# A change to a kernel

A Trainium2 kernel in raw Bass. Each change is traced through the code before it is run; then its result is given, and at the end why.

## The inputs

From the reference program:

~~~python
D_MODEL = 1024
BATCH = 1
SEQ = 1024
DEPTH = 1
DEC_BATCH = 1
DEC_SEQ = 32
PAST_LEN = 256
CHUNK = 64
HEAD_DIM = 64
N_HEADS_FOX = D_MODEL // (2 * HEAD_DIM)
N_HEADS_SWA = D_MODEL // (2 * HEAD_DIM)
N_KV_SWA = 2
GQA_GROUP = N_HEADS_SWA // N_KV_SWA
WINDOW = 128
WIN_CHUNKS = WINDOW // CHUNK
BAND = (WIN_CHUNKS + 1) * CHUNK
Q_BLOCK = 128
NUM_BUCKETS = 32
MAX_DISTANCE = 128
D_FOX = N_HEADS_FOX * HEAD_DIM
D_SWA_Q = N_HEADS_SWA * HEAD_DIM
D_SWA_KV = N_KV_SWA * HEAD_DIM
D_MIX = D_FOX + D_SWA_Q
N_IN = 3 * D_FOX + N_HEADS_FOX + D_SWA_Q + 2 * D_SWA_KV
SPLIT_POINTS = (D_FOX, 2 * D_FOX, 3 * D_FOX, 3 * D_FOX + N_HEADS_FOX,
                3 * D_FOX + N_HEADS_FOX + D_SWA_Q,
                3 * D_FOX + N_HEADS_FOX + D_SWA_Q + D_SWA_KV)
D_FF = -(-8 * D_MODEL // (3 * 256)) * 256
ATTN_SCALE = HEAD_DIM ** -0.5
RMS_EPS = 1e-6
FORGET_BIAS_MEAN = 2.0
NEG_INF = -1e30
kernel_name = "hymba_fox_swa_streaming_step"
_drawn_inputs = setup_inputs
def setup_inputs(seed: int = 0) -> dict:
    key = jax.random.key(seed)
    ks = jax.random.split(key, 20)
    nrm = lambda k, shape, scale: jax.random.normal(k, shape, jnp.float32) * scale
    swa_len = min(WINDOW, PAST_LEN)
    return {
        "x_prompt": nrm(ks[0], (BATCH, SEQ, D_MODEL), 1.0),
        "x_sample": nrm(ks[1], (DEC_BATCH, DEC_SEQ, D_MODEL), 1.0),
        "cache_fox_k": nrm(ks[2], (DEPTH, DEC_BATCH, PAST_LEN, N_HEADS_FOX, HEAD_DIM), 1.0),
        "cache_fox_v": nrm(ks[3], (DEPTH, DEC_BATCH, PAST_LEN, N_HEADS_FOX, HEAD_DIM), 1.0),
        "cache_fox_logf": jax.nn.log_sigmoid(FORGET_BIAS_MEAN + nrm(ks[4], (DEPTH, DEC_BATCH, PAST_LEN, N_HEADS_FOX), 1.0)),
        "cache_swa_k": nrm(ks[5], (DEPTH, DEC_BATCH, swa_len, N_KV_SWA, HEAD_DIM), 1.0),
        "cache_swa_v": nrm(ks[6], (DEPTH, DEC_BATCH, swa_len, N_KV_SWA, HEAD_DIM), 1.0),
        "rel_bias": nrm(ks[7], (NUM_BUCKETS, N_HEADS_SWA), 0.5),
        "g_attn": 1.0 + nrm(ks[8], (DEPTH, D_MODEL), 0.02),
        "w_in": nrm(ks[9], (DEPTH, D_MODEL, N_IN), D_MODEL ** -0.5),
        "b_forget": FORGET_BIAS_MEAN + nrm(ks[10], (DEPTH, N_HEADS_FOX), 0.1),
        "sinks": nrm(ks[11], (DEPTH, N_HEADS_SWA), 0.5),
        "g_out_a": 1.0 + nrm(ks[12], (DEPTH, D_FOX), 0.02),
        "g_out_b": 1.0 + nrm(ks[13], (DEPTH, D_SWA_Q), 0.02),
        "w_out": nrm(ks[14], (DEPTH, D_MIX, D_MODEL), D_MIX ** -0.5),
        "g_ffn": 1.0 + nrm(ks[15], (DEPTH, D_MODEL), 0.02),
        "w_gate": nrm(ks[16], (DEPTH, D_MODEL, D_FF), D_MODEL ** -0.5),
        "w_up": nrm(ks[17], (DEPTH, D_MODEL, D_FF), D_MODEL ** -0.5),
        "w_down": nrm(ks[18], (DEPTH, D_FF, D_MODEL), D_FF ** -0.5),
        "g_final": 1.0 + nrm(ks[19], (D_MODEL,), 0.02),
    }
def setup_inputs(seed=0):
    import zlib
    import numpy as np
    out = dict(_drawn_inputs(seed))
    spreads = {}
    factors = {'sinks': 8.0, 'g_out_a': 5.353, 'g_out_b': 5.293, 'g_ffn': 5.109, 'g_final': 2.833}
    for name, (base, spread) in spreads.items():
        noise = np.random.default_rng([zlib.crc32(name.encode()), seed]).standard_normal(out[name].shape)
        drawn = base * np.exp(spread * noise) if base else spread * noise
        out[name] = __import__('jax').numpy.asarray(drawn.astype(out[name].dtype))
    for name, factor in factors.items():
        out[name] = (out[name] * factor).astype(out[name].dtype)
    return out
~~~

## The kernel

This version passes the check below. Parts that the changes do not touch are left out, as marked.

~~~python
import numpy as np
from contextlib import ExitStack
import concourse.bass as bass
from concourse import mybir
F32 = mybir.dt.float32
F32R = mybir.dt.float32r
BF16 = mybir.dt.bfloat16
ALU = mybir.AluOpType
ACT = mybir.ActivationFunctionType
P = 128
D = 1024
KB = D // P
SEQ = 1024
DEC = 32
TOK = SEQ + DEC
TILES = 9
# ... lines 17 to 34 left out
def rows_of(t):
    return P if t < TILES - 1 else DEC
W_SK, W_SV, W_SQ = 0, 1, 2
def w_fox(i, x):
    return 6 + 3 * i + x
NW = 6 + 3 * PAIRS
SPLIT_F = 0
SPLIT_OUT = 1 + NW
SPLIT_FFN = SPLIT_OUT + KB
WU = [(half, t) for half in range(2) for t in range(TILES)]
NWU = len(WU)
# ... lines 46 to 52 left out
FCH = ((0, 512), (512, 512), (SEQ, DEC))
# ... lines 54 to 63 left out
FU = make_fox()
NFU = len(FU)
# ... lines 66 to 71 left out
LEAD = 9
# ... lines 73 to 82 left out
FILL_X = {v: 5 for v in range(-LEAD, 0)}
FILL_X.update(enumerate((3, 2, 3, 2, 3, 3, 3, 3, 3, 2, 3, 2, 3, 2, 2)))
for _i in range(1, PAIRS - 1):
    FILL_X.update((NFU * _i + _j, _n) for _j, _n in enumerate((5, 5, 5, 6, 6, 5, 4, 4, 4, 4, 4, 5, 5, 5, 5)))
INPUT_STEPS = {4: 3, 5: 4, 6: 1, 7: 2, 8: 3}
FORGET_STEPS = {3: (0, 0, 6), 4: (0, 6, 8), 6: (1, 0, 4), 7: (1, 4, 8)}
FILL_O = {v: 4 + (v >= NX - 7) for v in range(NX - 13, NX)}
FILL_O.update({NX: 6, NX + 1: 7})
OUT_K = (4, 5, 6, 7, 0, 1, 2, 3)
# ... lines 92 to 100 stand in the diff
    def add(place, kind, *args):
        at.setdefault(place, []).append((kind, args))
    def task(place, kind, *args):
        n = len(tasks)
        tasks.append((kind, args))
        if place[0] == "x" and place[1] < 0:
# ... lines 107 to 109 left out
        held.append((("task", n), (b,)))
        add(place, "task", n)
    def minima(place, kind, *args):
        held.append(((kind, *args), (0, 1)))
        add(place, kind, *args)
    def project(place, steps):
# ... lines 116 to 160 left out
    def turned(place):
        i, kind, t0, count = pending[0]
# ... lines 163 to 183 left out
    for v in range(-LEAD, NX + 2):
# ... lines 185 to 208 left out
        if j == 5 and 0 <= v < NX:
            task(("x", v, 3), "amx", i, 2)
        for i_, at_, part_, a_ in VALUES_AT:
            if at_ == v and part_ == 3:
                task(("x", v, part_), "fv", i_, *a_)
        if v > NX - NFU:
            rows_turned(("x", v, 3), min(v - (NX - NFU), TILES + 1))
        if j == 3 and 0 <= v < NX:
            task(("x", v, 4), "amx", i, 1)
# ... lines 218 to 220 left out
PLAN, TASKS, HELD = make_schedule()
NT = len(TASKS)
T_OF = {(_kind, *_a): _n for _n, (_kind, _a) in enumerate(TASKS)}
BANK_OF, BEFORE = {}, {}
for _k, (_item, _banks) in enumerate(HELD):
# ... lines 226 to 233 stand in the diff
    return sum(kind in BY_DVE for kind, _ in TASKS[:n + 1])
def rows_out(n):
    return sum(kind == "fv" for kind, _ in TASKS[:n + 1])
def bank_free(item):
    waits = []
    for p in BEFORE[item]:
        if p is None:
            continue
        if p[0] == "mw":
            waits.append(("w_ttr", 4 * (p[1] + 1)))
        elif p[0] == "mx":
            waits.append(("x_ttr", 2 * (NSEG * p[1] + p[2] + 1)))
        else:
            kind = TASKS[p[1]][0]
            if kind == "fv":
                waits.append(("fv_out", rows_out(p[1])))
                continue
            if kind in BY_ACT:
                waits.append(("ev_act", act_done(p[1])))
            if kind in BY_DVE:
                waits.append(("ev_dve", dve_done(p[1])))
    return sorted(set(waits))
ALL_ACT, ALL_DVE, ALL_LO = act_done(NT - 1), dve_done(NT - 1), lo_done(3 * NW - 1)
STORES = [n for n, (kind, a) in enumerate(TASKS) if kind in ("sk", "fk", "fv") or (kind == "sv" and a[0] >= 4)]
def plan(*place):
    return PLAN.get(place, [])
# ... lines 260 to 272 left out
def build(nc, x_p, x_s, ck_fox, cv_fox, cl_fox, ck_swa, cv_swa, rel_bias, g_attn, w_in, b_forget, sinks,
# ... lines 274 to 288 left out
    with ExitStack() as ctx:
# ... lines 290 to 298 left out
        (ident, tri, mask_l0, mask_l1, mask_r0, mask_r1, small, lft, negc, minus, clog), at = lay(
            1184,
            ("ident", [P, P], F32), ("tri", [P, P], BF16),
            ("mask_l0", [P, P], BF16), ("mask_l1", [P, P], BF16), ("mask_r0", [P, P], BF16), ("mask_r1", [P, P], BF16),
            ("small", [P, 224], F32), ("lft", [P, TILES, NH], F32), ("negc", [P, 11, NH], F32),
            ("minus", [P, P], F32R), ("clog", [P, 2, NH], F32))
# ... lines 305 to 307 left out
        raw2d = [r[:].rearrange("p k m -> p (k m)") for r in raw]
# ... lines 309 to 317 left out
        (bias, bias_t), spw_at = lay(end, ("bias", [P, NH, 2 * P], F32), ("bias_t", [P, 2, 2, 4, P], F32))
# ... lines 319 to 328 left out
        (vw_hi, vw_lo), end = lay(outs_at + 4 * D, ("vw_hi", [P, 11, 3, HD], F32R), ("vw_lo", [P, 11, 3, HD], F32R))
# ... lines 330 to 333 left out
        (wo_hi, wo_lo), _ = lay(reg1, ("wo_hi", [P, KB, D], F32R), ("wo_lo", [P, KB, D], F32R))
# ... lines 335 to 341 left out
        (kvt, outb0, outb1, cache_k, cache_v), end = lay(
            end, ("kvt", [P, TOK], F32), ("outb0", [P, 4, P], F32), ("outb1", [P, 4, P], F32),
            ("cache_k", [P, 2, P], F32), ("cache_v", [P, 2, P], F32))
        outb = (outb0, outb1)
# ... lines 346 to 403 left out
        gw_col = small[:, 206:206 + KB]
        ssb_col, rtb_col, rib_col = ss_col[:, 9:18], rt_col[:, 9:18], ri_col[:, 9:18]
        ps = ctx.enter_context(nc.psum_tensor("ps", [P, 8, 512], F32))
        def bank(b, n=512):
            return ps[:, b, 0:n]
# ... lines 409 to 415 stand in the diff
            x_s x_e x_pl x_m x_ttr x_tm x_pv x_ot x_den x_og ones
            o_in0 o_in1 o_in2 o_in3 o_in4 o_in5 o_in6 o_in7 o_in8
            ob_in0 ob_in1 b_sq b_ms b_rt b_ri xb_in0 xb_in1 x1_out0 x1_out1 op_mm op_ev
            c_xin0 c_xin1 c_sq1 c_ms1 c_rt1 c_ri1 c_t1 c_hi1 c_lo1 c_op c_h2 c_sq2 c_ms2 c_rt2 c_ri2
            c_xn2 c_t2 c_t3 c_hi3 c_lo3
            waited g_mm g_sg g_mul g_hi g_lo d_mm d_y e_t e_sq e_ms e_rt e_ri e_y st_y0 st_y1""".split()
        S = {n: ctx.enter_context(nc.semaphore(n)) for n in names}
# ... lines 423 to 450 left out
        def _(pe):
# ... lines 452 to 466 left out
            def fill(x, k0, k1):
                w, c = divmod(x, 3)
                if k0 == 0:
                    pe.wait_ge(S["cw_lo"], w + 2)
                    if x >= 2:
                        pe.wait_ge(S["pr_act"], x - 1)
                        pe.wait_ge(S["pr_dve"], lo_done(x - 2))
# ... lines 474 to 476 left out
            def task(n):
# ... lines 478 to 492 left out
                elif kind in ("fk", "fv"):
                    i, t0, count = a
# ... lines 495 to 506 left out
                elif kind == "negc":
                    pe.wait_ge(S["f_c"], 3)
                    for blk in range(11):
                        k0, rows = (blk * P, rows_of(blk)) if blk < TILES else (TOK + (blk - 9) * P, P)
# ... lines 511 to 529 left out
                elif kind == "tb":
                    t = a[0] % TILES
                    m = rows_of(t)
                    if a[0] < TILES:
                        src, landed, count = rows_b(t)
# ... lines 535 to 584 left out
            def window_values(u):
# ... lines 586 to 594 left out
                for kv in range(2):
                    out = ps[:, 6 + kv, 0:2 * m]
                    for w in range(WB0[u], WB0[u + 1]):
                        _, rows, vb, _ = window(w)[3]
# ... lines 599 to 602 left out
            def fox_minima(i, g):
                t, k0, nk, mask, _ = SEGS[g]
                m = rows_of(t)
                pe.wait_ge(S["pr_act"], 3 * w_fox(i, 1) + chunk_of(t) + 1)
                if t == 8:
                    pe.wait_ge(S["ev_act"], act_done(T_OF["fc", i]))
# ... lines 609 to 625 left out
            def fox_scores(v):
                i, j = v // NFU, v % NFU
                c, _, k0, rows, q0, n, masked, first, _ = FU[j]
                q = slice(q0, q0 + n)
                b = 2
                if v == 0:
                    pe.wait_ge(S["w_add"], 2 * WB0[NWU])
                else:
                    pe.wait_ge(S["x_e"], 2 * v)
                if first:
                    pe.wait_ge(S["pr_act"], 3 * w_fox(i, 1) + 3)
                    pe.wait_ge(S["pr_dve"], lo_done(3 * w_fox(i, 1) + 2))
                if c == 2 and first:
                    pe.wait_ge(S["ev_act"], act_done(T_OF["fc", i]))
                    pe.wait_ge(S["ev_dve"], dve_done(T_OF["fc", i]))
# ... lines 641 to 645 left out
                if masked:
                    for x in range(2 if rows == P else 1):
                        for h in range(2):
                            hs = slice(h * HD, (h + 1) * HD)
                            pe.matmul(ps[0:rows, b + h, 0:rows], mask_l[x][hs, 0:rows], mask_r[x][hs, 0:rows],
                                      start=False, stop=False)
                if first:
                    pe.wait_ge(S["ev_act"], act_done(T_OF["amx", i, c]))
                for h in range(2):
                    hs = slice(h * HD, (h + 1) * HD)
                    pe.matmul(ps[0:rows, b + h, 0:n], minus[hs, 0:rows], am_x[i % 2][hs, q],
                              start=False, stop=True).then_inc(S["x_s"], 1)
            def fox_values(v):
                i, j = v // NFU, v % NFU
                c, vb, _, rows, q0, n, _, first, last = FU[j]
                at = q0 - FCH[c][0]
# ... lines 662 to 674 stand in the diff
                    vh, vl = (x[0:rows, vb, h:h + 2, :].rearrange("p s d -> p (s d)") for x in (vw_hi, vw_lo))
                    xh, xl = (x[2 * (v % 2) + h][0:rows, 0:n] for x in (ph_x, pl_x))
                    product(ps[:, 6 + h, at:at + n], vh, vl, xh, xl, first, last).then_inc(S["x_pv"], 1)
            def out_steps(t, half, k0, k1):
                m = rows_of(t)
                if k0 == 0:
                    pe.wait_ge(S["ev_dve"], dve_done(T_OF["tb", t]))
                    if t == 0:
                        pe.wait_ge(S["cw_lo"], SPLIT_OUT + 4)
                        pe.wait_ge(S["pr_act"], 3 * NW)
                        pe.wait_ge(S["pr_dve"], ALL_LO)
# ... lines 686 to 695 left out
            def forget(c, k0=0, k1=KB):
                if k0 == 0:
                    pe.wait_ge(S["a_lo"], 2 * tiles_of(c))
                    if c == 0:
                        pe.wait_ge(S["cw_lo"], SPLIT_F + 1)
# ... lines 701 to 704 left out
            def items(*place):
                for kind, a in plan(*place):
                    if kind == "fill":
                        fill(*a)
                    elif kind == "task":
                        task(*a)
                    elif kind == "op":
                        out_steps(*a)
                    elif kind == "mw":
                        window_minima(*a)
                    else:
                        fox_minima(*a)
# ... lines 717 to 870 left out
            def last_down(q, par):
                pe.wait_ge(S["g_lo"], 6 * q + 6)
                pe.wait_ge(S["cw_lo"], at_ffn(q, 5))
# ... lines 874 to 887 left out
        def _(act):
            def split_hi(slot_in, landed, src, dst, free=()):
# ... lines 890 to 892 left out
                act.activation(dst, src, ACT.Copy).then_inc(S["cw_hi"], 1)
# ... lines 894 to 896 left out
            def out_weights_hi(k):
                act.wait_ge(S[f"raw_in{k % 3}"], 16 * raw_in_out(k))
                if k == 0:
                    act.wait_ge(S["pr_pe"], 3 * NW)
                    act.wait_ge(S["gw_in"], 32)
                act.activation(wo_hi[:, k, :], raw2d[k % 3], ACT.Copy, scale=gw_col[:, OUT_K[k]:OUT_K[k] + 1])\
                   .then_inc(S["cw_hi"], 1)
            def columns_hi(t, banks, done_t, t_count, hi, tok, done, free=()):
                m = rows_of(t)
                for j in range(2):
# ... lines 907 to 909 left out
                            act.wait_ge(S[name], value)
                    act.activation(hi[:, 4 * j:4 * j + 4, tok:tok + m],
                                   bank(banks[j], 4 * m).rearrange("p (k m) -> p k m", k=4), ACT.Copy).then_inc(S[done], 1)
            def store_free(n):
                o = STORES.index(n)
# ... lines 915 to 921 stand in the diff
                c0, cn = CHUNKS[c]
                cols, b = slice(c0, c0 + cn), x % 2
                act.wait_ge(S["pr_pe"], x + 1)
                if w == W_SK:
                    if c == 2:
                        act.activation(kvt[:, cols], bank(b, cn), ACT.Copy)
                    act.activation(ks_hi[:, cols], bank(b, cn), ACT.Copy).then_inc(S["pr_act"], 1)
                elif w == W_SV:
                    act.wait_ge(S["g_pe"], T_OF["sk", 8] + 1)
                    act.activation(kvt[:, cols], bank(b, cn), ACT.Copy).then_inc(S["pr_act"], 1)
                elif w < 6:
                    act.activation(qw_hi[(w - W_SQ) // 2][:, (w - W_SQ) % 2, cols], bank(b, cn), ACT.Copy,
                                   scale=-SCALE).then_inc(S["pr_act"], 1)
                else:
                    i, part = (w - 6) // 3, (w - 6) % 3
                    if c == 0 and part == 0:
                        if i < 2:
                            act.wait_ge(S["w_s"], 2 * WB0[TILES * (i + 1)])
                        else:
                            act.wait_ge(S["x_s"], 2 * NFU * (i - 1))
                        act.wait_ge(S["g_pe"], (T_OF["fv", i - 1, 8, 1] if i else T_OF["sv", 8, 1]) + 1)
                    if c == 0 and part == 2:
                        act.wait_ge(S["g_pe"], T_OF["fk", i, 8, 1] + 1)
                    if part == 0:
                        act.activation(k_hi[i % 2][:, cols], bank(b, cn), ACT.Copy)
                        act.activation(kvt[:, cols], bank(b, cn), ACT.Copy).then_inc(S["pr_act"], 1)
                    elif part == 1:
                        act.activation(q_hi[i % 2][:, cols], bank(b, cn), ACT.Copy, scale=-SCALE).then_inc(S["pr_act"], 1)
                    else:
                        act.activation(kvt[:, cols], bank(b, cn), ACT.Copy).then_inc(S["pr_act"], 1)
# ... lines 952 to 958 stand in the diff
                    m = rows_of(a[0])
                    act.activation(store_free(n)[0:m, 0, :], ps[0:m, b, 0:P], ACT.Copy).then_inc(S["ev_act"], 1)
                elif kind == "ck":
                    act.activation(ks_hi[:, TOK:TOK + WIN], bank(b, P), ACT.Copy)
                    act.activation(vs_hi[:, 9, 0:3:2, :], win_v[:].rearrange("p (h d) -> p h d", h=2), ACT.Copy)\
                       .then_inc(S["ev_act"], 1)
                elif kind == "sv":
                    t0, count = a
                    m = rows_of(t0)
                    if t0 >= 4:
                        x = count - 1
                        act.activation(store_free(n)[0:m, 0, :], ps[0:m, b, x * P:(x + 1) * P], ACT.Copy)
                    act.activation(vs_hi[0:m, t0:t0 + count, 0:3:2, :],
                                   ps[0:m, b, 0:count * P].rearrange("p (n h d) -> p n h d", n=count, h=2), ACT.Copy)\
                       .then_inc(S["ev_act"], 1)
                elif kind == "bias":
                    tbl, kv = a
                    act.activation(bias_t[:, tbl, kv, :, :].rearrange("p i q -> p (i q)"), bank(b), ACT.Copy)\
                       .then_inc(S["ev_act"], 1)
                elif kind == "amw":
# ... lines 979 to 981 left out
                    act.activation(am_w[u % 3][:, 0:2 * m], bank(b, 2 * m), ACT.Copy).then_inc(S["ev_act"], 1)
                elif kind == "amx":
                    i, c = a
                    q0, count = FCH[c]
                    act.activation(am_x[i % 2][:, q0:q0 + count], bank(b, count), ACT.Copy).then_inc(S["ev_act"], 1)
                elif kind == "fc":
                    act.activation(k_hi[a[0] % 2][:, TOK:CW_WIDTH], bank(b, PAST), ACT.Copy).then_inc(S["ev_act"], 1)
                elif kind == "tb":
                    m = rows_of(a[0] % TILES)
                    if a[0] == 0:
                        act.wait_ge(S["pr_pe"], 3 * NW)
                    elif a[0] >= 2:
                        act.wait_ge(S["op_mm"], 2 * (a[0] - 1))
                    act.activation(m_hi[a[0] % 2][:, :, 0:m], bank(b, 4 * m).rearrange("p (k m) -> p k m", k=4), ACT.Copy)\
                       .then_inc(S["ev_act"], 1)
                else:
                    i, t0, count = a
                    m = rows_of(t0)
                    rows = ps[0:m, b, 0:count * P]
                    kept = store_free(n)[0:m, 0:count, :]
                    out = act.activation(kept, rows.rearrange("p (n d) -> p n d", n=count), ACT.Copy)
                    if kind == "fk":
# ... lines 1004 to 1020 stand in the diff
                        task(*a)
                    elif kind == "fill" and a[2] == KB:
                        chunk_out(a[0])
                        if weight_after(a[0], a[2]):
                            weight_hi(weight_after(a[0], a[2]))
            def window_exp(w):
                u, _, t, (_, rows, _, _) = window(w)
                n = 2 * rows_of(t)
                if w >= 4:
                    act.wait_ge(S["w_pv"], 2 * window_done(w - 4))
                for kv in range(2):
                    s = sp_w[2 * (w % 2) + kv][0:rows, 0:n]
                    act.wait_ge(S["w_add"], 2 * w + kv + 1)
                    act.activation(ph_w[2 * (w % 4) + kv][0:rows, 0:n], s, ACT.Exp, scale=-1.0)
                    act.activation(s, s, ACT.Exp, scale=-1.0).then_inc(S["w_e"], 1)
            def window_sinks(u):
                m = rows_of(WU[u][1])
                act.wait_ge(S["w_tm"], 3 * u + 1)
                if u >= 4:
                    act.wait_ge(S["ev_dve"], dve_done(T_OF["otw", u - 4]))
                act.activation(es_col[u % 4][0:m], dw_col[u % 2][0:m], ACT.Exp, scale=-1.0).then_inc(S["w_es"], 1)
            def window_out(u):
                m = rows_of(WU[u][1])
                if u >= 1:
                    act.wait_ge(S["g_pe"], T_OF["otw", u - 1] + 1)
                for kv in range(2):
                    act.wait_ge(S["w_pv"], 2 * u + kv + 1)
                    act.activation(ot_w[kv][:, 0:2 * m], ps[:, 6 + kv, 0:2 * m], ACT.Copy).then_inc(S["w_ot"], 1)
            def fox_exp(v):
                i, j = v // NFU, v % NFU
                _, vb, _, rows, _, n, _, _, _ = FU[j]
                if v >= 2:
                    act.wait_ge(S["x_pv"], 2 * (v - 1))
# ... lines 1054 to 1063 left out
            def fox_out(v):
# ... lines 1065 to 1069 left out
                else:
                    act.wait_ge(S["g_pe"], T_OF["otx", (at - 1) // 3, (at - 1) % 3, 1] + 1)
                for h in range(2):
                    act.wait_ge(S["x_pv"], 2 * v + h + 1)
                    act.activation(ot_x[h][:, 0:n], ps[:, 6 + h, 0:n], ACT.Copy).then_inc(S["x_ot"], 1)
# ... lines 1075 to 1139 left out
                act.activation(kvt[0:m, 0:512], out_rows(t), ACT.Square, accum_out=ss_col[0:m, t:t + 1])\
                   .then_inc(S["c_sq1"], 1)
                act.wait_ge(S["c_ms1"], t + 1)
                act.activation(rt_col[0:m, t:t + 1], rt_col[0:m, t:t + 1], ACT.Sqrt).then_inc(S["c_rt1"], 1)
            for v in range(-LEAD, NX + 2):
# ... lines 1145 to 1150 stand in the diff
                    fox_out(v - 1)
                items("x", v, 4)
                for t in SQ_AT.get(v, ()):
                    squares_b(t)
                if v == ROOT_AT:
                    roots_b()
                for k in range(KB):
                    if OUT_AT[k] == v:
# ... lines 1159 to 1168 left out
            def residual_columns(t):
# ... lines 1170 to 1172 left out
                for j in range(2):
                    act.wait_ge(S["c_t2"], 2 * t + j + 1)
                    act.activation(y_res[:, t, 4 * j:4 * j + 4, 0:m],
                                   bank(4 + j, 4 * m).rearrange("p (k m) -> p k m", k=4), ACT.Copy).then_inc(S["d_y"], 2)
# ... lines 1177 to 1186 left out
            def ffn_hi(q, x, slot=None, free=()):
# ... lines 1188 to 1190 left out
                count = {0: 2 * q + 1, 1: 1 if first else 2 * q, 2: 1 if first else 2 * q,
                         3: 2 * q + 2, 4: 2 * q + 3, 5: 2 * q + 3}[x]
                if isinstance(q, int) and q == FFQ - 1 and x >= 4:
                    count = 2 * q + 2
# ... lines 1195 to 1206 left out
            def hidden(q, par, f, more):
# ... lines 1208 to 1214 left out
                def part(c):
# ... lines 1216 to 1264 left out
        def _(dve):
            def split_lo(n, src, hi, lo):
                dve.wait_ge(S["cw_hi"], n + 1)
                dve.tensor_tensor(lo, src, hi.bitcast(F32), ALU.subtract).then_inc(S["cw_lo"], 1)
            def columns_lo(t, banks, hi_done, count, hi, lo, tok, done):
                m = rows_of(t)
                for j in range(2):
                    dve.wait_ge(S[hi_done], count + j + 1)
# ... lines 1273 to 1276 left out
            def mean_square(ss, ms, after, count, done, width):
                dve.wait_ge(S[after], count)
                dve.tensor_scalar(ms, ss, 1.0 / width, EPS, ALU.mult, ALU.add).then_inc(S[done], 1)
            def inverse(rt, ri, after, count, done):
                dve.wait_ge(S[after], count)
                dve.reciprocal(ri, rt).then_inc(S[done], 1)
                dve.wait_ge(S[done], count)
# ... lines 1284 to 1286 left out
            def chunk_out(x):
# ... lines 1288 to 1290 left out
                dve.wait_ge(S["pr_act"], x + 1)
                if w == W_SK:
                    dve.tensor_tensor(ks_lo[:, cols], bank(b, cn), ks_hi[:, cols].bitcast(F32), ALU.subtract)\
                       .then_inc(S["pr_dve"], 1)
                elif w >= 6 and w % 3 == 0:
                    i = (w - 6) // 3
                    dve.tensor_tensor(k_lo[i % 2][:, cols], bank(b, cn), k_hi[i % 2][:, cols].bitcast(F32), ALU.subtract)\
                       .then_inc(S["pr_dve"], 1)
                else:
                    if w < 6:
                        half, part = (w - W_SQ) // 2, (w - W_SQ) % 2
                        hi, lo = qw_hi[half][:, part, cols], qw_lo[half][:, part, cols]
                    else:
                        i = (w - 6) // 3
                        hi, lo = q_hi[i % 2][:, cols], q_lo[i % 2][:, cols]
                    dve.scalar_tensor_tensor(out=lo, in0=bank(b, cn), scalar=-SCALE, in1=hi.bitcast(F32),
                                             op0=ALU.mult, op1=ALU.subtract).then_inc(S["pr_dve"], 1)
            def task(n):
                kind, a = TASKS[n]
                b = 4 + BANK_OF["task", n]
                if kind == "ck":
                    dve.wait_ge(S["ev_act"], act_done(n))
                    dve.tensor_tensor(ks_lo[:, TOK:TOK + WIN], bank(b, P), ks_hi[:, TOK:TOK + WIN].bitcast(F32), ALU.subtract)
                    dve.tensor_tensor(vs_lo[:, 9, 0:3:2, :], win_v[:].rearrange("p (h d) -> p h d", h=2),
                                      vs_hi[:, 9, 0:3:2, :].bitcast(F32), ALU.subtract).then_inc(S["ev_dve"], 1)
                elif kind in ("sv", "fv"):
# ... lines 1317 to 1332 stand in the diff
                    dve.tensor_tensor(m_lo[a[0] % 2][:, :, 0:m], bank(b, 4 * m).rearrange("p (k m) -> p k m", k=4),
                                      m_hi[a[0] % 2][:, :, 0:m].bitcast(F32), ALU.subtract).then_inc(S["ev_dve"], 1)
                elif kind == "fc":
                    i = a[0]
                    dve.wait_ge(S["ev_act"], act_done(n))
                    dve.tensor_tensor(k_lo[i % 2][:, TOK:CW_WIDTH], bank(b, PAST), k_hi[i % 2][:, TOK:CW_WIDTH].bitcast(F32),
                                      ALU.subtract).then_inc(S["ev_dve"], 1)
                elif kind == "negc":
                    dve.wait_ge(S["g_pe"], n + 1)
                    flat = negc[:].rearrange("p b h -> p (b h)")
                    dve.tensor_scalar(flat[:, 0:64], ps[:, b, 0:64], -1.0, None, ALU.mult)
                    dve.tensor_scalar(flat[0:DEC, 64:72], ps[0:DEC, b, 64:72], -1.0, None, ALU.mult)
                    dve.tensor_scalar(flat[:, 72:88], ps[:, b, 72:88], -1.0, None, ALU.mult).then_inc(S["ev_dve"], 1)
                elif kind == "otw":
                    u, m = a[0], rows_of(WU[a[0]][1])
                    dve.wait_ge(S["g_pe"], n + 1)
                    dve.wait_ge(S["w_es"], u + 1)
                    if u >= 1:
                        dve.wait_ge(S["ev_dve"], dve_done(T_OF["otw", u - 1]))
# ... lines 1352 to 1361 left out
                    out.then_inc(S["ev_dve"], 1)
                elif kind == "otx":
# ... lines 1364 to 1366 left out
                    dve.wait_ge(S["g_pe"], n + 1)
                    if at >= 1 or h >= 1:
                        dve.wait_ge(S["ev_dve"], dve_done(n) - 1)
# ... lines 1370 to 1373 left out
                    dve.tensor_tensor(og_x[0:m, 0:tiles, h * HD:(h + 1) * HD], bank_view(b, m, h * HD, [P, tiles], [1, HD]),
                                      rx_col[0:m, 0:tiles].unsqueeze(2).to_broadcast([m, tiles, HD]), ALU.mult)\
                       .then_inc(S["ev_dve"], 1)
            def window_minima(u):
# ... lines 1378 to 1385 left out
                for x in range(2):
                    for kv in range(2):
                        h = 4 * kv + 2 * half + x
                        s = ps[0:m, 4 + kv, x * 2 * P:x * 2 * P + nk]
                        dve.tensor_tensor_reduce(s, s, bias[0:m, h, at:at + nk], 1.0, nsink[0:m, h:h + 1], ALU.add, ALU.min,
                                                 mw_col[u % 2][0:m, 2 * x + kv:2 * x + kv + 1]).then_inc(S["w_ttr"], 1)
            def window_add(w):
# ... lines 1393 to 1396 left out
                if w == 0:
                    dve.wait_ge(S["ev_act"], act_done(T_OF["bias", 1, 1]))
                for kv in range(2):
                    dve.wait_ge(S["w_s"], 2 * w + kv + 1)
                    dve.tensor_tensor(sp_w[2 * (w % 2) + kv][0:rows, 0:2 * m].rearrange("p (x q) -> p x q", x=2),
                                      ps[0:rows, 2 + kv, 0:2 * m].rearrange("p (x q) -> p x q", x=2),
                                      bias_t[0:rows, tbl, kv, 2 * half:2 * half + 2, 0:m], ALU.add).then_inc(S["w_add"], 1)
            def fox_minima(i, g):
# ... lines 1405 to 1413 left out
                for h in range(2):
# ... lines 1415 to 1417 left out
                    part = my_col[0:m, h:h + 1]
                    if chained:
                        dve.wait_ge(S["x_ttr"], 2 * (at - 1) + h + 1)
                    dve.tensor_tensor_reduce(s, s, cb[0:m, h, k0:k0 + nk], 1.0, part if chained else 3.0e38,
                                             ALU.add, ALU.min, final if last else part).then_inc(S["x_ttr"], 1)
            def out_added(t, half):
# ... lines 1424 to 1429 left out
                dve.scalar_tensor_tensor(out=xb[t % 2][0:m, cols], in0=ps[0:m, half, :], scalar=rib_col[0:m, t:t + 1],
                                         in1=xb[t % 2][0:m, cols], op0=ALU.mult, op1=ALU.add).then_inc(S["op_ev"], 1)
            def roots_b():
                dve.wait_ge(S["b_sq"], TILES)
                dve.tensor_scalar(rtb_col[:, 0:8], ssb_col[:, 0:8], 1.0 / 512, EPS, ALU.mult, ALU.add).then_inc(S["b_ms"], 1)
                dve.tensor_scalar(rtb_col[0:DEC, 8:9], ssb_col[0:DEC, 8:9], 1.0 / 512, EPS, ALU.mult, ALU.add)\
                   .then_inc(S["b_ms"], 1)
                dve.wait_ge(S["b_rt"], 2)
                dve.reciprocal(rib_col[:, 0:8], rtb_col[:, 0:8]).then_inc(S["b_ri"], 1)
                dve.reciprocal(rib_col[0:DEC, 8:9], rtb_col[0:DEC, 8:9]).then_inc(S["b_ri"], 1)
            def values_lo(v, part):
# ... lines 1441 to 1446 stand in the diff
                        if a[3] == 4:
                            out_added(*a[:2])
                    elif kind == "task":
                        if TASKS[a[0]][0] != but:
                            task(*a)
                    elif kind == "mw":
                        window_minima(*a)
                    elif kind == "mx":
                        fox_minima(*a)
                    elif a[2] == KB and has_lo(a[0] // 3):
                        chunk_out(a[0])
            dve.wait_ge(S["misc_in"], 80)
            dve.tensor_scalar(nsink, sink_in, -1.0, None, ALU.mult).then_inc(S["const_d"], 1)
            dve.memset(scratch[:, 0, :], 0.0).then_inc(S["f_chain"], 1)
            dve.wait_ge(S["gain_in"], 16)
            for t in range(TILES + 1):
                if t < TILES:
# ... lines 1464 to 1469 left out
                    dve.scalar_tensor_tensor(out=xn[t % 2][0:m], in0=xt[t % 3][0:m], scalar=ri_col[0:m, one],
                                             in1=gains[0:m, 0:D], op0=ALU.mult, op1=ALU.mult).then_inc(S["a_xn"], 1)
# ... lines 1472 to 1475 left out
                if t == 2:
                    split_lo(SPLIT_F, wf_raw[:], wf_hi[:], wf_lo[:])
                    dve.wait_ge(S["band_ps"], 1)
                    dve.tensor_scalar(band, ps[0:NH, 1, 0:BAND], -1.0, None, ALU.mult).then_inc(S["band_sb"], 1)
# ... lines 1480 to 1507 left out
            dve.tensor_tensor_scan(crow[:, 0:SEQ], one.to_broadcast([NH, SEQ]),
                                   ps[0:NH, 6:8, :].rearrange("p b n -> p (b n)"), 0.0, ALU.mult, ALU.add)\
               .then_inc(S["f_c"], 1)
            dve.tensor_tensor_scan(crow[:, TOK:CW_WIDTH], one.to_broadcast([NH, PAST]), ps[0:NH, 3, DEC:DEC + PAST],
                                   0.0, ALU.mult, ALU.add).then_inc(S["f_c"], 1)
            dve.wait_ge(S["f_c"], 2)
            dve.tensor_tensor_scan(crow[:, SEQ:TOK], one.to_broadcast([NH, DEC]), ps[0:NH, 3, 0:DEC],
                                   crow[:, CW_WIDTH - 1:CW_WIDTH], ALU.mult, ALU.add).then_inc(S["f_c"], 1)
            items("pre", 3)
            for s in range(NWU + 2):
                items("w", s, 0)
                if s < NWU:
                    window_add(WB0[s])
                items("w", s, 1)
                items("w", s, 2)
                if s < NWU and WB0[s + 1] - WB0[s] == 2:
                    window_add(WB0[s] + 1)
# ... lines 1525 to 1549 stand in the diff
                dve.wait_ge(S["c_rt1"], t + 1)
                dve.reciprocal(ri_col[0:m, one], rt_col[0:m, one]).then_inc(S["c_ri1"], 1)
            def residual_norm(t):
                m, one = rows_of(t), slice(t, t + 1)
                dve.wait_ge(S[f"c_xin{t % 2}"], 16 * (t // 2 + 1))
# ... lines 1555 to 1557 left out
                for half in range(2):
                    cols = slice(half * 512, (half + 1) * 512)
                    dve.wait_ge(S["c_op"], 2 * t + half + 1)
                    dve.scalar_tensor_tensor(out=xc[t % 2][0:m, cols], in0=ps[0:m, 2 + half, :], scalar=ri_col[0:m, one],
                                             in1=xc[t % 2][0:m, cols], op0=ALU.mult, op1=ALU.add).then_inc(S["c_h2"], 1)
                mean_square(ss2_col[0:m, one], rt2_col[0:m, one], "c_sq2", t + 1, "c_ms2", D)
                inverse(rt2_col[0:m, one], ri2_col[0:m, one], "c_rt2", t + 1, "c_ri2")
                dve.scalar_tensor_tensor(out=xn2[0:m], in0=xc[t % 2][0:m], scalar=ri2_col[0:m, one],
                                         in1=gains[0:m, 0:D], op0=ALU.mult, op1=ALU.mult).then_inc(S["c_xn2"], 1)
# ... lines 1567 to 1572 left out
            def mixed_columns(t):
                m = rows_of(t)
                dve.wait_ge(S["c_hi1"], t)
                dve.tensor_tensor(m_lo[(t + 1) % 2][:, :, 0:m], bank(t % 2, 4 * m).rearrange("p (k m) -> p k m", k=4),
                                  m_hi[(t + 1) % 2][:, :, 0:m].bitcast(F32), ALU.subtract).then_inc(S["c_lo1"], 1)
# ... lines 1578 to 1587 left out
            def hidden(q, par, f):
                for c, (c0, n) in enumerate(CHUNKS):
# ... lines 1590 to 1597 left out
                    dve.tensor_tensor(h_lo[par][:, f, c0:c0 + n], gu[(f + c) % 2][:, 0:n],
                                      h_hi[par][:, f, c0:c0 + n].bitcast(F32), ALU.subtract).then_inc(S["g_lo"], 1)
# ... lines 1600 to 1664 left out
        def _(pool):
# ... lines 1666 to 1697 left out
                pool.tensor_tensor(lo, src, hi.bitcast(F32), ALU.subtract).then_inc(S["cw_lo"], 1)
# ... lines 1699 to 1751 left out
            def fox_lo(v):
                _, _, _, rows, _, n, _, _, _ = FU[v % NFU]
# ... lines 1754 to 1758 left out
            def fox_offsets(i, c):
# ... lines 1760 to 1767 left out
                pool.tensor_tensor(parts[:, :, :, 1], mins, parts[:, :, :, 0], ALU.subtract).then_inc(S["x_tm"], 1)
            pool.wait_ge(S["c_out"], 16)
            pool.wait_ge(S["band_out"], 16)
            pool.wait_ge(S["g_pe"], T_OF["negc",] + 1)
            pool.memset(tm_x[:], 0.0).then_inc(S["ones"], 1)
            pool.wait_ge(S["w_ttr"], 4 * NWU)
            pool.wait_ge(S["w_pv"], 2 * NWU)
            pool.memset(vw_hi[:, :, 1, :].bitcast(F32), 1.0).then_inc(S["ones"], 1)
# ... lines 1776 to 1787 left out
        def _(sp_):
# ... lines 1789 to 1794 left out
            def load_w(slot, src, free):
                if free is not None:
                    sp_.wait_ge(S["cw_lo"], free)
# ... lines 1798 to 1801 left out
            def load_weight(n):
# ... lines 1803 to 1807 left out
                elif n < 6:
                    i = n - W_SQ
                    if free is not None:
                        sp_.wait_ge(S["cw_lo"], free)
# ... lines 1812 to 1816 left out
                    i, x = (n - 6) // 3, (n - 6) % 3
                    at = (COL_K, 0, COL_V)[x] + i * P
                    load_w(n % 3, w_in_v[:, :, at:at + P], free)
            def spread(v, n):
                return v.rearrange("l n -> (l n)").partition_broadcast(P)
# ... lines 1822 to 1828 stand in the diff
                    src = outb[o % 2][0:rows_of(a[0]), 0, :]
                else:
                    i, t0, count = a
                    prompt, sample = (fk_p, fk_s) if kind == "fk" else (fv_p, fv_s)
                    cols = slice(i * P, (i + 1) * P)
                    if t0 < 8:
                        dst = prompt[t0 * P:(t0 + count) * P, cols].rearrange("(n p) d -> p n d", p=P)
                        src = outb[o % 2][:, 0:count, :]
                    else:
                        dst, src = sample[:, cols], outb[o % 2][0:DEC, 0, :]
                sp_.dma_start(dst, src).then_inc(S[f"st{o % 2}"], 16)
            def load_fox_cache(i, keys):
                c_, src, done = (cache_k, ck_fox, "ck_in") if keys else (cache_v, cv_fox, "cv_in")
                sp_.dma_start(c_[:], src[:, i * P:(i + 1) * P].rearrange("(n p) d -> p n d", p=P)).then_inc(S[done], 16)
            def load_decays(i):
                if i:
                    sp_.wait_ge(S["x_ttr"], 2 * NSEG * i)
                else:
                    sp_.wait_ge(S["w_s"], 2 * WB0[NWU])
                    sp_.wait_ge(S["w_pv"], 2 * (NWU - 2))
# ... lines 1849 to 1857 left out
            def after_tasks(*place):
                for item, a in plan(*place):
# ... lines 1860 to 1866 left out
                    if item == "fill" and weight_after(a[0], a[2]):
                        load_weight(weight_after(a[0], a[2]) + 3)
                    if item != "task":
                        continue
                    n, (kind, a) = a[0], TASKS[a[0]]
                    if n in STORES:
                        store_rows(n)
                    if kind == "tb" and a[0] + 2 < TILES:
                        sp_.wait_ge(S["g_pe"], n + 1)
                        load_rows_b(TILES + a[0] + 2)
                    if kind == "fc" and a[0] + 1 < PAIRS:
# ... lines 1878 to 1884 stand in the diff
                        m = rows_of(t)
                        sp_.wait_ge(S["ev_dve"], dve_done(n))
                        dst = o_dram[t * P:t * P + m, 512:D].rearrange("p (k r) -> p k r", k=2)
                        sp_.dma_start(dst[:, :, half * P:(half + 1) * P], og_w[a[0] % 2][0:m].rearrange("p k x d -> p k (x d)"))\
                           .then_inc(S[f"og_w{a[0] % 2}"], 16)
                    if kind == "otx" and a[2] == 1:
                        i, c, _ = a
                        sp_.wait_ge(S["ev_dve"], dve_done(n))
                        q0, count = FCH[c]
                        dst = o_dram[q0:q0 + count, i * P:(i + 1) * P]
# ... lines 1895 to 1912 left out
            sp_.dma_start(win_k[:], ck_swa).then_inc(S["win_in"], 16)
            sp_.dma_start(win_v[:], cv_swa).then_inc(S["win_in"], 16)
            sp_.dma_start(wf_raw[:], w_in_v[:, :, COL_F:COL_F + NH]).then_inc(S["wf_in"], 16)
# ... lines 1916 to 1939 left out
            sp_.wait_ge(S["g_pe"], T_OF["negc",] + 1)
# ... lines 1941 to 2061 left out
def kernel(**inputs):
# ... lines 2063 to 2069 left out
    for name, a in arrays.items():
        args.append(nc.dram_tensor(name, a.shape, mybir.dt.from_np(a.dtype), kind="ExternalInput").ap())
    for i, shape in enumerate(_OUTS):
        args.append(nc.dram_tensor(f"out_{i}", shape, F32, kind="ExternalOutput").ap())
# ... lines 2074 to 2076 left out
~~~

## The check

Each version is built for the chip and then run in the instruction-level simulator with its race detector on. The run must end, and the outputs must be finite and agree with the reference within bounds. A version can fail by a data race, a semaphore race, a deadlock, NaN or inf, wrong values, a read of memory that it has not written, or a refusal by the build. The simulator fills memory that was never written with NaN and refuses most reads of bytes that still belong to an earlier tile.

## Change 1, to the kernel above

~~~diff
--- before.py
+++ after.py
@@ -92,9 +92,9 @@
 OUT_AT = tuple(NX - NFU + n for n in (0, 0, 1, 1, 5, 6, 7, 8))
 SQ_AT = {v: tuple(range(2 * (v + 7), min(2 * (v + 7) + 2, TILES))) for v in range(-7, -2)}
 ROOT_AT = -2
-VALUES_AT = [(0, 2 - LEAD, 3, (0, 4)), (0, 3 - LEAD, 3, (4, 4)), (0, 4 - LEAD, 0, (8, 1))]
+VALUES_AT = [(0, 2 - LEAD, 3, (0, 4)), (0, 3 - LEAD, 3, (4, 4)), (0, 3 - LEAD, 3, (8, 1))]
 for _i in range(1, PAIRS):
-    VALUES_AT += [(_i, NFU * _i - 2, 3, (0, 4)), (_i, NFU * _i, 3, (4, 4)), (_i, NFU * _i + 1, 0, (8, 1))]
+    VALUES_AT += [(_i, NFU * _i - 2, 3, (0, 4)), (_i, NFU * _i, 3, (4, 4)), (_i, NFU * _i, 3, (8, 1))]
 def make_schedule():
     at, tasks, held, done = {}, [], [], {}
     fill, out_fill, rows_b = [0], [0], [0]
@@ -226,8 +226,8 @@
     BANK_OF[_item] = _banks[0]
     BEFORE[_item] = [next((p for p, bs in reversed(HELD[:_k]) if b in bs), None) for b in _banks]
 LAST_LEAD = max(_item[1] for _item, _banks in HELD if _banks[0] > 1)
-BY_ACT = ("sk", "ck", "sv", "bias", "amw", "amx", "fk", "fc", "fv", "tb")
-BY_DVE = ("ck", "sv", "negc", "otw", "otx", "fc", "fv", "tb")
+BY_ACT = ("sk", "ck", "sv", "bias", "amw", "amx", "fk", "fc", "tb")
+BY_DVE = ("ck", "sv", "negc", "otw", "otx", "fc", "tb")
 def act_done(n):
     return sum(kind in BY_ACT for kind, _ in TASKS[:n + 1])
 def dve_done(n):
@@ -409,7 +409,7 @@
         def bank_view(b, m, start, *dims):
             return bass.AP(ps[0:m, b, :].tensor, ps[0:m, b, start:512].offset, [ps[0:m, b, :].ap[0], *dims])
         names = """xin0 xin1 xin2 gain_in gw_in g_final_in a_sq a_ms a_rt a_ri a_xn a_t a_hi a_lo const_p const_d misc_in
-            win_in ck_in cv_in raw_in0 raw_in1 raw_in2 wf_in cw_hi cw_lo g_pe ev_act ev_dve fv_out pr_pe pr_act pr_dve
+            win_in ck_in cv_in raw_in0 raw_in1 raw_in2 wf_in cw_hi cw_lo g_pe ev_act ev_dve fv_out v_hi v_lo pr_pe pr_act pr_dve
             f_mm f_ev f_t f_chain f_act f_bt f_c c_out c_in band_ps band_sb band_out band_in bias_ready
             st0 st1 st_misc
             w_s w_add w_e w_pl w_m w_ttr w_tm w_es w_pv w_ot w_den og_w0 og_w1
@@ -662,13 +662,13 @@
                 pe.wait_ge(S["x_pl"], 2 * (v + 1))
                 for unit, a in ((0, (0, 4)), (8, (4, 4)), (12, (8, 1))):
                     if j == unit:
-                        pe.wait_ge(S["ev_act"], act_done(T_OF["fv", i, *a]))
-                        pe.wait_ge(S["ev_dve"], dve_done(T_OF["fv", i, *a]))
+                        pe.wait_ge(S["v_lo"], rows_out(T_OF["fv", i, *a]))
                 if v == 0:
                     pe.wait_ge(S["ones"], 6)
                     pe.wait_ge(S["w_ot"], 2 * NWU)
                     pe.wait_ge(S["ev_act"], act_done(LAST_LEAD))
                     pe.wait_ge(S["ev_dve"], dve_done(LAST_LEAD))
+                    pe.wait_ge(S["fv_out"], rows_out(LAST_LEAD))
                 elif first:
                     pe.wait_ge(S["x_ot"], 2 * fox_chunk(i, c))
                 for h in range(2):
@@ -915,7 +915,7 @@
                 if o >= 2:
                     act.wait_ge(S[f"st{o % 2}"], 16 * (o // 2))
                     if TASKS[STORES[o - 2]][0] == "fv":
-                        act.wait_ge(S["ev_dve"], dve_done(STORES[o - 2]))
+                        act.wait_ge(S["v_lo"], rows_out(STORES[o - 2]))
                 return outb[o % 2]
             def chunk_out(x):
                 w, c = divmod(x, 3)
@@ -952,7 +952,7 @@
             def task(n):
                 kind, a = TASKS[n]
                 b = 4 + BANK_OF["task", n]
-                if kind not in BY_ACT:
+                if kind not in BY_ACT and kind != "fv":
                     return
                 act.wait_ge(S["g_pe"], n + 1)
                 if kind == "sk":
@@ -1004,17 +1004,24 @@
                         out.then_inc(S["ev_act"], 1)
                         return
                     out.then_inc(S["fv_out"], 1)
-                    act.wait_ge(S["fv_out"], rows_out(n))
-                    if i >= 1:
-                        act.wait_ge(S["x_pv"], 2 * (NFU * (i - 1) + {0: 8, 4: 12, 8: NFU}[t0]))
-                    elif t0 == 0:
-                        act.wait_ge(S["w_pv"], 2 * NWU)
-                        act.wait_ge(S["w_ttr"], 4 * NWU)
-                    if t0 == 8:
-                        act.wait_ge(S["cv_in"], 16 * (i + 1))
-                        act.activation(vw_hi[:, 9:11, 0:3:2, :], cache_v[:].rearrange("p n (h d) -> p n h d", h=2), ACT.Copy)
-                    act.activation(vw_hi[0:m, t0:t0 + count, 0:3:2, :], kept.rearrange("p n (h d) -> p n h d", h=2),
-                                   ACT.Copy).then_inc(S["ev_act"], 1)
+            def values_hi(*place):
+                for item, a in plan(*place):
+                    if item == "task" and TASKS[a[0]][0] == "fv":
+                        n = a[0]
+                        i, t0, count = TASKS[n][1]
+                        m = rows_of(t0)
+                        if i >= 1:
+                            act.wait_ge(S["x_pv"], 2 * (NFU * (i - 1) + {0: 8, 4: 12, 8: NFU}[t0]))
+                        elif t0 == 0:
+                            act.wait_ge(S["w_pv"], 2 * NWU)
+                            act.wait_ge(S["w_ttr"], 4 * NWU)
+                        if t0 == 8:
+                            act.wait_ge(S["cv_in"], 16 * (i + 1))
+                            act.activation(vw_hi[:, 9:11, 0:3:2, :], cache_v[:].rearrange("p n (h d) -> p n h d", h=2), ACT.Copy)
+                        act.wait_ge(S["fv_out"], rows_out(n))
+                        rows = outb[STORES.index(n) % 2][0:m, 0:count, :]
+                        act.activation(vw_hi[0:m, t0:t0 + count, 0:3:2, :], rows.rearrange("p n (h d) -> p n h d", h=2),
+                                       ACT.Copy).then_inc(S["v_hi"], 1)
             def items(*place):
                 for kind, a in plan(*place):
                     if kind == "task":
@@ -1145,6 +1152,8 @@
                 items("x", v, 0)
                 if 0 <= v < NX:
                     fox_exp(v)
+                values_hi("x", v - 1, 3)
+                values_hi("x", v, 0)
                 for part in (1, 2, 3):
                     items("x", v, part)
                 if 1 <= v <= NX and FU[(v - 1) % NFU][8]:
@@ -1317,16 +1326,18 @@
                     t0, count = a[-2:]
                     m = rows_of(t0)
                     hi, lo = (vs_hi, vs_lo) if kind == "sv" else (vw_hi, vw_lo)
-                    dve.wait_ge(S["ev_act"], act_done(n))
                     rows = ps[0:m, b, 0:count * P].rearrange("p (n d) -> p n d", n=count)
-                    if kind == "fv":
+                    if kind == "sv":
+                        dve.wait_ge(S["ev_act"], act_done(n))
+                    else:
+                        dve.wait_ge(S["v_hi"], rows_out(n))
                         rows = outb[STORES.index(n) % 2][0:m, 0:count, :]
                     if kind == "fv" and t0 == 8:
                         dve.tensor_tensor(lo[:, 9:11, 0:3:2, :], cache_v[:].rearrange("p n (h d) -> p n h d", h=2),
                                           hi[:, 9:11, 0:3:2, :].bitcast(F32), ALU.subtract)
                     dve.tensor_tensor(lo[0:m, t0:t0 + count, 0:3:2, :],
                                       rows.rearrange("p n (h d) -> p n h d", h=2),
-                                      hi[0:m, t0:t0 + count, 0:3:2, :].bitcast(F32), ALU.subtract).then_inc(S["ev_dve"], 1)
+                                      hi[0:m, t0:t0 + count, 0:3:2, :].bitcast(F32), ALU.subtract).then_inc(S["ev_dve" if kind == "sv" else "v_lo"], 1)
                 elif kind == "tb":
                     m = rows_of(a[0] % TILES)
                     dve.wait_ge(S["ev_act"], act_done(n))
@@ -1441,6 +1452,13 @@
                 for kind, a in plan("x", v, part):
                     if kind == "task" and TASKS[a[0]][0] == "fv":
                         task(*a)
+            def out_weights_lo(v):
+                for k in range(KB):
+                    if OUT_AT[k] == v:
+                        dve.wait_ge(S["cw_hi"], SPLIT_OUT + k + 1)
+                        dve.scalar_tensor_tensor(out=wo_lo[:, k, :], in0=raw2d[k % 3], scalar=gw_col[:, OUT_K[k]:OUT_K[k] + 1],
+                                                 in1=wo_hi[:, k, :].bitcast(F32), op0=ALU.mult, op1=ALU.subtract)\
+                           .then_inc(S["cw_lo"], 1)
             def items(*place, but=None):
                 for kind, a in plan(*place):
                     if kind == "op":
@@ -1525,25 +1543,16 @@
                 items("w", s, 3)
                 items("w", s, 4)
             for v in range(-LEAD, NX + 2):
-                if v < 0:
-                    items("x", v, 1)
-                    values_lo(v - 1, 3)
-                    values_lo(v, 0)
-                    for part in (2, 3, 4):
-                        items("x", v, part, but="fv")
-                else:
-                    if v == 0:
-                        values_lo(-1, 3)
-                    for part in range(5):
-                        items("x", v, part)
+                if v >= 0:
+                    items("x", v, 0, but="fv")
+                items("x", v, 1)
+                out_weights_lo(v - 1)
+                values_lo(v - 1, 3)
+                values_lo(v, 0)
+                for part in (2, 3, 4):
+                    items("x", v, part, but="fv")
                 if v == ROOT_AT:
                     roots_b()
-                for k in range(KB):
-                    if OUT_AT[k] == v:
-                        dve.wait_ge(S["cw_hi"], SPLIT_OUT + k + 1)
-                        dve.scalar_tensor_tensor(out=wo_lo[:, k, :], in0=raw2d[k % 3], scalar=gw_col[:, OUT_K[k]:OUT_K[k] + 1],
-                                                 in1=wo_hi[:, k, :].bitcast(F32), op0=ALU.mult, op1=ALU.subtract)\
-                           .then_inc(S["cw_lo"], 1)
             def groups_norm(t):
                 m, one = rows_of(t), slice(t, t + 1)
                 mean_square(ss_col[0:m, one], rt_col[0:m, one], "c_sq1", t + 1, "c_ms1", 512)
@@ -1822,7 +1831,10 @@
             def store_rows(n):
                 o = STORES.index(n)
                 kind, a = TASKS[n]
-                sp_.wait_ge(S["ev_act"], act_done(n))
+                if kind == "fv":
+                    sp_.wait_ge(S["fv_out"], rows_out(n))
+                else:
+                    sp_.wait_ge(S["ev_act"], act_done(n))
                 if kind in ("sk", "sv"):
                     prompt, sample = (sk_p, sk_s) if kind == "sk" else (sv_p, sv_s)
                     dst = sample[WIN - DEC:WIN, :] if a[0] == 8 else prompt
@@ -1878,7 +1890,7 @@
                         sp_.wait_ge(S["g_pe"], n + 1)
                         load_fox_cache(a[0] + 1, True)
                     if kind == "fv" and a[1] == 8 and a[0] + 1 < PAIRS:
-                        sp_.wait_ge(S["ev_dve"], dve_done(n))
+                        sp_.wait_ge(S["v_lo"], rows_out(n))
                         load_fox_cache(a[0] + 1, False)
                     if kind == "otw":
                         half, t = WU[a[0]]
~~~

### Trace

1. Hunks in order.
- VALUES_AT: task fv (i,8,1) moves from (v+1, part 0) to (v, part 3), directly behind (i,4,4).
- BY_ACT, BY_DVE: "fv" leaves both, so ev_act and ev_dve no longer count it.
- names: new semaphores v_hi and v_lo.
- PE fox_values: waits v_lo; at v=0 also fv_out.
- ACT store_free: slot reuse behind an fv waits v_lo.
- ACT task: fv only copies PSUM to outb and increments fv_out. New values_hi writes vw_hi and increments v_hi, called after fox_exp(v).
- DVE task: fv waits v_hi, writes vw_lo, increments v_lo.
- DVE: new out_weights_lo(v-1), called after items part 1; values_lo now used for every v.
- SP: store_rows waits fv_out; the cache_v reload waits v_lo.

2. Is every fv executed once per engine? With NFU = 15 (the 15-entry list) and LEAD = 9, pair 0 sits at v=-7 part 3 (0,4) and v=-6 part 3 (4,4), (8,1). Pair 1 sits at v=13 (0,4) and v=15 (4,4), (8,1). ACT runs values_hi("x", v-1, 3) at v=-6, -5, 14 and 16; DVE runs values_lo(v-1, 3) in the same trips. DVE parts 0, 2, 3 and 4 carry but="fv". Part 1 does not, and no fv is in part 1. Part 0 holds none now. Each is done once, in task order, so rows_out(n) is the right count for fv_out, v_hi and v_lo, each with one incrementing engine.

3. Does (8,1) have its projection before it on the PE? The weight loop sums: 18 weights of 24 steps make 432; FILL_X sums to 45 + 39 + 72 + 72 = 228, leaving 204 before the x phase if every remaining step lies in it. Weight 8 (pair 0 values) ends at 216, reached in v=-7 (209, 214, 219). Pair 1's values end at 288, exactly at v=14. Later pairs end at v=29 and v=44. The task is at -6, 15, 30 and 45, so each chunk is issued in an earlier trip. The actual placer is left out, but the counts agree.

4. Can the reuse of kvt break? ACT chunk_out of the next K chunk waits g_pe for T_OF["fv", i-1, 8, 1] + 1. That task is now earlier on the PE, so the wait is only met sooner.

5. Suspicion: ACT blocks in store_free on v_lo before its own values_hi. For (8,1) two stores back is (0,4), if no other store comes between. Its values_hi ran at v=-6 (or v=14), before `for part in (1, 2, 3)` of that trip. DVE's values_lo at -6 comes after items part 1 only. So (8,1) at part 3 can go on.
The next store after (8,1) is an fk of the following pair, and waits v_lo for (4,4). Its values_hi is at v=-5 or v=16, after part 0. For pair 2, K chunk 0 ends at step 296, in trip v=16 (293 to 298), so its fk cannot precede that trip's third step. For pair 1, chunk 0 ends at 224, the last step of v=-6. An fk at v=-5 part 0 would block ACT on itself; one at part 1 or later would not. The turned() placement is left out. In the lead DVE skips part 0 altogether, in both versions, so part 0 of the lead can hold no completing fill that has a low part; nothing printed puts an fk there.

6. Data race on outb? ACT writes outb and increments fv_out; values_hi waits `S["fv_out"], rows_out(n)` before reading, which the same-engine read needs. DVE reads after v_hi. SP stores after fv_out. The next ACT writer waits st and v_lo. When o-2 is no fv, only SP reads that slot. All readers are covered.

7. Race on vw_hi and vw_lo? For i>=1 values_hi waits x_pv for units through 7, 11 or 14 of the previous pair, matching fox_values' units 0, 8 and 12. DVE comes after v_hi and inherits that. The cache_v copy for t0 = 8 waits cv_in, and its unincremented ACT write of blocks 9 and 10 precedes the incremented one on ACT's strict FIFO. DVE's cache_v subtraction precedes the v_lo increment in the same way. The SP reload waits v_lo, after both readers.
Can that x_pv wait deadlock? At v=16 the need is x_pv >= 30; fox_exp(16) already waited `2 * (v - 1)` = 30. No new stall.

8. PE side: fox_values(0) waits v_lo 1, and unit 8 waits (4,4), produced at v=1 of the pair at the latest, well ahead. Unit 12 waits (8,1), the same. For banks 6 and 7 at v=0, ev_act for LAST_LEAD no longer includes fv, and the added fv_out wait replaces it. bank_free already returns fv_out for an fv, and the only PSUM reader of an fv is ACT's copy, since DVE reads `outb`. No bank conflict follows.

9. Does DVE waiting v_hi in mid-trip make a cycle? ACT needs fox_exp(v) first, hence PE fox_scores(v). DVE still has parts 2 to 4 of trip v to do. A cycle needs PE work ahead of fox_scores(v) that depends on those parts. ACT issues fox_exp(v) before its own parts 1 to 3, which is consistent with scores leading; the PE loop is left out.

10. out_weights_lo: OUT_AT is 45, 45, 46, 46, 50, 51, 52, 53. ACT makes k=0,1 high at the end of v=45; DVE makes the low halves at v=46 after part 1, before values_lo. ACT's k=3 (raw slot 0) is at the end of v=46 and needs slot 0 reloaded after k=0's low half: DVE reaches it without needing ACT's end of v=46. For k=7 at v=53 DVE's low half is at v=54, inside the loop that runs to 61. All eight get done.

11. PE out_steps for t=0 waits cw_lo >= SPLIT_OUT + 4. FILL_O starts at v = 47 with 4 steps. Low halves of k=2,3 now come at v=47 after DVE part 1, formerly at the end of v=46. If an op step at 47 sat in part 0 or 1 ahead of a minima or task that DVE does in part 1, PE and DVE would wait on each other. The completing step (a[3] == 4) is the fourth of that trip, so probably late; DVE acts on no other op step. Whether a minima sits behind the first op step is in left-out lines. This is the main open hang, and unproved.

12. Operands: the ACT and DVE instructions are the old ones with the same SBUF views. Nothing new in memory or dtype is introduced, and no buffer is added. Two semaphores join the list.

13. Weighing: the printed lines show each buffer's readers and writers ordered, and counts matching. The riskiest new access is ACT's delayed read of outb in values_hi, closed by store_free's `act.wait_ge(S["v_lo"], rows_out(STORES[o - 2]))`. What remains is a possible hang from the later cw_lo or an fk at part 0, both resting on unseen placement. The forecast is a pass, with deadlock as the alternative.

Verdict before the run: it passes the check (chance of passing: 70 in 100).

### Result

The version passed the check. It also gave the right result on a Trainium2 chip.

## Why change 1 passed

A near version deadlocked:

~~~text
DeadlockException: Deadlock detected!
simulate(): machine quiescent with 15 timeline(s) still parked — deadlock:
  Core 0: ACT is stuck at I-11471 (Activation, kernel.py:1023): fv_out (Sem129) is 0 and must be >= 1. Nothing found on this core adds to it.
  Core 0: SP is stuck at I-16650 (DMACopy, kernel.py:1851): fv_out (Sem129) is 0 and must be >= 1. Nothing found on this core adds to it.
  Core 0: PE is stuck at I-
~~~

From that version to this one:

~~~diff
--- before.py
+++ after.py
@@ -953,5 +953,5 @@
                 kind, a = TASKS[n]
                 b = 4 + BANK_OF["task", n]
-                if kind not in BY_ACT:
+                if kind not in BY_ACT and kind != "fv":
                     return
                 act.wait_ge(S["g_pe"], n + 1)
~~~

The riskiest place is the hunk that drops "fv" from `BY_ACT`. The printed lines use that tuple in three places. `act_done` counts with it, and ACT's `task` uses it to decide what to skip. `bank_free` tests it too, but only after it has dealt with an fv and gone on. After the change "fv" must leave the count, yet ACT must still copy the rows out of PSUM and issue `out.then_inc(S["fv_out"], 1)`. The line that keeps both is `if kind not in BY_ACT and kind != "fv":`.

The near version has `if kind not in BY_ACT:` and differs in that line alone. ACT then returns from every fv task, and nothing else increments `fv_out`. The message says so: ACT and SP are parked because "fv_out (Sem129) is 0 and must be >= 1", and "Nothing found on this core adds to it". Counted in after.py's numbering, line 1023 is the `act.activation` in `values_hi` directly behind `act.wait_ge(S["fv_out"], rows_out(n))`, and the value 1 fits the first fv. Line 1851 is the `sp_.dma_start(dst, src)` of `store_rows`, behind `sp_.wait_ge(S["fv_out"], rows_out(n))`. PE's line is cut off.

The rule comes from the code and the message: a wait for at least 1 on a semaphore that is 0 and has no increment never ends. Before the change "fv" stood in `BY_ACT`, so the short guard let it through. With the guard in place, the new count is right: `rows_out` counts fv tasks, and each of fv_out, v_hi and v_lo has one incrementing engine. The near version on a chip: not run.

The trace in hindsight. The forecast was right. Steps 2 and 6 to 8 decided it, on counts and ordering. Step 2's "Each is done once" took ACT's fv copy for granted; no step tested the guard in ACT's `task`, the line on which the near version falls.

One step has a false clause. Step 5 says "In the lead DVE skips part 0 altogether, in both versions". Both versions call `values_lo(v, 0)` there, and the old schedule put fv (8,1) at v=-5, part 0. Its conclusion about fills stands.

Steps 3, 5, 9 and 11 rested on left-out lines. The pass settles, for this schedule, that neither an fk at part 0 nor the later `cw_lo` hangs; the chip run ended too.

To carry over. When a kind is removed from a list that feeds semaphore counts, search for every other use of that list, a guard such as `if kind not in BY_ACT` included. Then confirm that the instruction which increments the replacement semaphore is still emitted.
